# A change to a kernel

A Trainium2 kernel in raw Bass for eight cores. Each change is traced through the code before it is run; then its result is given, and at the end why.

## The inputs

From the reference program:

~~~python
D_MODEL = 1024
BATCH = 1
SEQ = 1024
DEPTH = 1
CHUNK = 64
EPS = 1e-6
SSM_HEADS = 16
SSM_HEAD_DIM = 64
SSM_WIDTH = SSM_HEADS * SSM_HEAD_DIM
SSM_GROUPS = 2
D_STATE = 128
SSM_CONV = 4
XBC_WIDTH = SSM_WIDTH + 2 * SSM_GROUPS * D_STATE
ATTN_HEADS = 16
KV_HEADS = 4
HEAD_DIM = 64
ATTN_WIDTH = ATTN_HEADS * HEAD_DIM
KV_WIDTH = KV_HEADS * HEAD_DIM
WINDOW = 128
WINDOW_CHUNKS = WINDOW // CHUNK
ROPE_DIMS = HEAD_DIM // 4
ROPE_THETA = 500000.0
MIX_WIDTH = SSM_WIDTH + ATTN_WIDTH
IN_WIDTH = SSM_WIDTH + XBC_WIDTH + SSM_HEADS + ATTN_WIDTH + 2 * KV_WIDTH
D_FF = 2816
FFN_CONV = 3
kernel_name = 'hymba_ssd_swa_sink_convglu_block'
_drawn_inputs = setup_inputs
def setup_inputs(seed: int = 0) -> dict:
    key = jax.random.key(seed)
    ks = jax.random.split(key, 20)
    f32 = jnp.float32
    x = jax.random.normal(ks[0], (BATCH, SEQ, D_MODEL), f32)
    offset = jax.random.randint(ks[1], (BATCH, 1), 0, 1024) * CHUNK
    positions = (offset + jnp.arange(SEQ)[None, :]).astype(jnp.int32)
    norm_mix = 1.0 + 0.02 * jax.random.normal(ks[2], (DEPTH, D_MODEL), f32)
    w_in = jax.random.normal(ks[3], (DEPTH, D_MODEL, IN_WIDTH), f32) * D_MODEL ** -0.5
    conv_w = jax.random.normal(ks[4], (DEPTH, SSM_CONV, XBC_WIDTH), f32) * SSM_CONV ** -0.5
    conv_b = 0.02 * jax.random.normal(ks[5], (DEPTH, XBC_WIDTH), f32)
    dt0 = jnp.exp(jax.random.uniform(ks[6], (DEPTH, SSM_HEADS), f32, np.log(1e-3), np.log(1e-1)))
    dt_bias = dt0 + jnp.log(-jnp.expm1(-dt0))
    a_log = jnp.log(jax.random.uniform(ks[7], (DEPTH, SSM_HEADS), f32, 1.0, 16.0))
    d_skip = 1.0 + 0.1 * jax.random.normal(ks[8], (DEPTH, SSM_HEADS), f32)
    ssm_norm = 1.0 + 0.02 * jax.random.normal(ks[9], (DEPTH, SSM_WIDTH), f32)
    q_norm = 1.0 + 0.02 * jax.random.normal(ks[10], (DEPTH, HEAD_DIM), f32)
    k_norm = 1.0 + 0.02 * jax.random.normal(ks[11], (DEPTH, HEAD_DIM), f32)
    sinks = 0.5 * jax.random.normal(ks[12], (DEPTH, ATTN_HEADS), f32)
    w_out = jax.random.normal(ks[13], (DEPTH, MIX_WIDTH, D_MODEL), f32) * MIX_WIDTH ** -0.5
    norm_ffn = 1.0 + 0.02 * jax.random.normal(ks[14], (DEPTH, D_MODEL), f32)
    w_ffn_in = jax.random.normal(ks[15], (DEPTH, D_MODEL, 2 * D_FF), f32) * D_MODEL ** -0.5
    ffn_conv_w = jax.random.normal(ks[16], (DEPTH, FFN_CONV, D_FF), f32) * FFN_CONV ** -0.5
    ffn_conv_b = 0.02 * jax.random.normal(ks[17], (DEPTH, D_FF), f32)
    w_ffn_out = jax.random.normal(ks[18], (DEPTH, D_FF, D_MODEL), f32) * D_FF ** -0.5
    return {'x': x, 'positions': positions, 'norm_mix': norm_mix, 'w_in': w_in,
            'conv_w': conv_w, 'conv_b': conv_b, 'dt_bias': dt_bias, 'a_log': a_log,
            'd_skip': d_skip, 'ssm_norm': ssm_norm, 'q_norm': q_norm, 'k_norm': k_norm,
            'sinks': sinks, 'w_out': w_out, 'norm_ffn': norm_ffn, 'w_ffn_in': w_ffn_in,
            'ffn_conv_w': ffn_conv_w, 'ffn_conv_b': ffn_conv_b, 'w_ffn_out': w_ffn_out}
def setup_inputs(seed=0):
    import zlib
    import numpy as np
    out = dict(_drawn_inputs(seed))
    spreads = {}
    factors = {'norm_mix': 2.829,
     'conv_b': 2.997,
     'ssm_norm': 4.523,
     'q_norm': 8.0,
     'k_norm': 8.0,
     'sinks': 8.0,
     'norm_ffn': 4.507,
     'ffn_conv_b': 6.382,
     'd_skip': 40.526}
    for name, (base, spread) in spreads.items():
        noise = np.random.default_rng([zlib.crc32(name.encode()), seed]).standard_normal(out[name].shape)
        drawn = base * np.exp(spread * noise) if base else spread * noise
        out[name] = __import__('jax').numpy.asarray(drawn.astype(out[name].dtype))
    for name, factor in factors.items():
        out[name] = (out[name] * factor).astype(out[name].dtype)
    return out
~~~

## The kernel

This version passes the check below. Parts that the changes do not touch are left out, as marked.

~~~python
from contextlib import ExitStack
import numpy as np
import concourse.bass as bass
from concourse import mybir
F32 = mybir.dt.float32
F32R = mybir.dt.float32r
I32 = mybir.dt.int32
ACT = mybir.ActivationFunctionType
ALU = mybir.AluOpType
AX = mybir.AxisListType
NCORES = 8
P = 128
L = 1024
D = 1024
NK = D // P
# ... lines 16 to 18 left out
SSM_H, SSM_P, SSM_G, STATE, SSM_CONV = 16, 64, 2, 128, 4
SSM_W = SSM_H * SSM_P
Q_H, KV_H, HD, CHUNK = 16, 4, 64, 64
# ... lines 22 to 29 left out
D_FF = 2816
NF = D_FF // P
FFN_CONV = 3
BIG = 1e30
OWN = L // NCORES
HALO = FFN_CONV - 1
NE = OWN + HALO
# ... lines 37 to 40 left out
NQ, QC0 = OWN + QPAD, L - OWN - QPAD
# ... lines 42 to 44 left out
NCHUNK = L // NCH
PRE_T = KEY0 // P
# ... lines 47 to 57 stand in the diff
    if _f < NF:
        FFN_ORDER.append(("gate", _f))
    if _f + GROUP < NF:
        FFN_ORDER.append(("value", _f + GROUP))
    if _f >= DOWN_LAG:
        FFN_ORDER.append(("down", _f - DOWN_LAG))
WINDOWS = [("k", 0), ("k", 1), ("v", 0), ("v", 1), ("C", 0), ("C", 1)] + [("q", n) for n in range(8)]
LATE_WINDOWS = [("z", n) for n in range(8)]
COLUMNS = {"k": (KEY0, NKEY), "v": (KEY0, NKEY), "C": (CC0, NC_), "q": (QC0, NQ), "z": (E0, NE)}
NPAIR = len(WINDOWS) // 2
PAIRS = (WINDOWS + LATE_WINDOWS)[::2]
BLOCKS = [("B", g) for g in range(SSM_G)] + [("x", j) for j in range(NK)]
UNITS = WINDOWS + BLOCKS + LATE_WINDOWS + [("attn", m) for m in range(NK)] + [("ssm", m) for m in range(NK)] + FFN_ORDER
# ... lines 71 to 73 left out
SPLIT = [UNIT[name] for name in BLOCKS] + [UNIT[name] for name in FFN_ORDER if name[0] != "gate"]
SPLIT_NO = {UNITS[u]: n for n, u in enumerate(SPLIT)}
NBUF = 3
def buf(n):
    return n % 2 if n < NB else (n - NB) % NBUF
# ... lines 79 to 85 left out
NVEC = _n
# ... lines 87 to 90 left out
NCST = _n
# ... lines 92 to 97 left out
class Chain:
    def __init__(self, eng, sem):
        self.eng, self.sem, self.n = eng, sem, 0
    def link(self, ins, meanwhile=lambda: None):
        ins.then_inc(self.sem, 1)
        self.n += 1
        meanwhile()
        self.eng.wait_ge(self.sem, self.n)
def over(ap, n):
    return ap.unsqueeze(1).to_broadcast([ap.shape[0], n, ap.shape[1]])
def each(ap, n):
    return ap.unsqueeze(2).to_broadcast([ap.shape[0], ap.shape[1], n])
def share(nc, ctx, *groups):
    size = lambda group: sum(-(-int(np.prod(shape[1:])) // 8) * 8 for _, shape, _ in group)
    most, out = max(size(g) for g in groups), {}
    for n, group in enumerate(groups):
        last = n == len(groups) - 1
        with ExitStack() as brief:
# ... lines 116 to 118 left out
            if last and size(group) < most:
                ctx.enter_context(nc.sbuf_tensor(f"rest_of_{group[0][0]}", [P, most - size(group)], F32))
    return out
def build():
# ... lines 123 to 133 left out
    sb = lambda name, shape, dt=F32: ctx.enter_context(nc.sbuf_tensor(name, shape, dt))
    sem = lambda name: ctx.enter_context(nc.semaphore(name))
    vec, cst = sb("vec_sb", [P, NVEC]), sb("cst_sb", [P, NCST])
# ... lines 137 to 145 left out
    xd = [sb(f"xd{n}", [P, NE]) for n in range(2)]
    CT = sb("CT", [P, SSM_G, NE])
    zy = sb("zy", [P, 2, NK, NE])
# ... lines 149 to 154 stand in the diff
    top, ntop, sink_arg, sink_exp, row_sum, inv = (sb(n, [P, 17]) for n in ("top", "ntop", "sink_arg", "sink_exp", "row_sum", "inv"))
# ... lines 156 to 161 stand in the diff
                  ("k_wide", [P, 8, HD], F32), ("craw", [P, 2, NC_], F32), ("cconv", [P, 2, NE], F32), ("rest_of_scan", [P, scan_size // 4], F32),
                  ("rest", [P, 2, NKEY], F32), ("qraw", [P, 8 * NQ], F32), ("turned", [P, 2, NKEY], F32), ("qsq", [P, 8 * NQ], F32)],
# ... lines 164 to 166 left out
    x_sb, aT, probT, ang, turns, wave, ksq, k_wide, craw, cconv, rest, qraw, turned, qsq = (
        late[n] for n in ("x_sb", "aT", "probT", "ang", "turns", "wave", "ksq", "k_wide", "craw", "cconv", "rest", "qraw", "turned", "qsq"))
# ... lines 169 to 184 stand in the diff
    x_sq = [sq.rearrange("p (k t) -> p k t", k=NK) for sq in (flat3(zy)[:, 0:NK * NCH], three["conv"][:, :, :].rearrange("p a b -> p (a b)"))]
    k_wave, q_wave = turns, rest[:, :, 0:NQ]
    first = share(nc, ctx, [("hT", [P, NK, 2, L], F32R)],
                  [(f"raw{s}", [P, D], F32) for s in range(EARLY_SLOTS, SLOTS)] + [("w_hi2", [P, D], F32R), ("w_lo2", [P, D], F32R)]
# ... lines 189 to 193 left out
    psum = lambda name, banks: ctx.enter_context(nc.psum_tensor(name, [P, banks, 512], F32))
    pa, pt, pu = psum("ps_proj", 4), psum("ps_turn", 2), psum("ps_attn", 2)
    ident, ones, upto, after, pair, half, fold = (cst[:, CST[n]] for n in ("ident", "ones", "upto", "after", "pair", "half", "fold"))
# ... lines 197 to 199 left out
    flat = lambda ap: ap.rearrange("p a b -> p (a b)")
# ... lines 201 to 216 left out
    decay_ps = pu[:, 1, 0:2 * NE]
# ... lines 218 to 228 left out
    vec_in, cst_in, pos_in, wdt_in, xe_in, out_stored = (sem(n) for n in ("vec_in", "cst_in", "pos_in", "wdt_in", "xe_in", "out_stored"))
    x_in = [sem(f"x_in{n}") for n in range(NCHUNK + 1)]
    raw_in = [sem(f"raw_in{n}") for n in range(SLOTS)]
    w_hi_done, w_lo_done, used, split_used, taken = (sem(n) for n in ("w_hi_done", "w_lo_done", "used", "split_used", "taken"))
    eps_set, x_squared, x_scaled, x_halved, x_summed, rms_done, rs_done, h_hi, h_lo, h_kept = (
        sem(n) for n in ("eps_set", "x_squared", "x_scaled", "x_halved", "x_summed", "rms_done", "rs_done", "h_hi", "h_lo", "h_kept"))
    vector_step, pool_step = sem("vector_step"), sem("pool_step")
    angles, waved = sem("angles"), sem("waved")
    k_sq, k_perm, k_ss, k_ms_done, k_widened, k_rs_turned, k_cos, k_done = (
        sem(n) for n in ("k_sq", "k_perm", "k_ss", "k_ms_done", "k_widened", "k_rs_turned", "k_cos", "k_done"))
    q_sq, q_perm, q_ss, q_ms_done, q_rs_done, q_cos, q_done = (
        sem(n) for n in ("q_sq", "q_perm", "q_ss", "q_ms_done", "q_rs_done", "q_cos", "q_done"))
    v_turned, v_done, c_conv, c_silu = (sem(n) for n in ("v_turned", "v_done", "c_conv", "c_silu"))
# ... lines 242 to 247 stand in the diff
        sem(n) for n in ("half_done", "pre_done", "conv_begun", "conv_done", "silu", "turned_x", "tile_read", "cb_mm", "st_mm", "st_copied"))
    spread_done, decay_mm, seg_done, w_exp, c_exp, W_done, Ce_done, xd_done, y_mm, y_done = (
        sem(n) for n in ("spread_done", "decay_mm", "seg_done", "w_exp", "c_exp", "W_done", "Ce_done", "xd_done", "y_mm", "y_done"))
    z_silu, gated, y_sq, e_added, e_summed, e_rms, e_rs_done, mixS_done = (
        sem(n) for n in ("z_silu", "gated", "y_sq", "e_added", "e_summed", "e_rms", "e_rs_done", "mixS_done"))
    attn_added, xn_done, xn_sq, h2_done, xn_turned, xnT_done = (
        sem(n) for n in ("attn_added", "xn_done", "xn_sq", "h2_done", "xn_turned", "xnT_done"))
    rs_turned, token_rs_done = sem("rs_turned"), sem("token_rs_done")
    h2_hi, h2_lo, value_copied, value_turned = (sem(n) for n in ("h2_hi", "h2_lo", "value_copied", "value_turned"))
    gate_read, cv_begun, cv_done, cv_silu, hidf_done, hid_hi, hid_lo, left_made, o_left, o_right = (
        sem(n) for n in ("gate_read", "cv_begun", "cv_done", "cv_silu", "hidf_done", "hid_hi", "hid_lo", "left_made", "o_left", "o_right"))
# ... lines 259 to 267 left out
    with ctx, nc.Block() as block:
        @block.sync
        def _(sp):
            def unit(u):
                if u == U_OUT:
                    sp.wait_ge(split_used, NB)
                    sp.dma_start(xe[:, :, :], xe_d).then_inc(xe_in, 16)
                if BEFORE[u] in SPLIT and slot(u) >= EARLY_SLOTS and u < U_OUT + SLOTS:
                    sp.wait_ge(split_used, NB)
# ... lines 277 to 288 left out
            sp.dma_start(cst[:, :], cst_d).then_inc(cst_in, 16)
# ... lines 290 to 302 left out
            for n in range(2):
                cols = slice(n * 512, (n + 1) * 512)
# ... lines 305 to 308 left out
        def _(act):
            def split_hi(n):
                wait_raw(act, SPLIT[n])
                if PRIOR[n] is not None:
                    act.wait_ge(split_used, PRIOR[n] + 1)
                nc.scalar.activation(w_hi[buf(n)][:, :], raw[slot(SPLIT[n])][:, :], ACT.Copy).then_inc(w_hi_done, 1)
# ... lines 315 to 336 left out
            def exps(a):
# ... lines 338 to 342 left out
                nc.scalar.activation(sink_exp[:, cs], sink_arg[:, cs], ACT.Exp).then_inc(exp_done, 1)
            def copy_probT(a):
                act.wait_ge(prob_turned, a + 1)
                n = 1 if a == 0 else 8
                nc.scalar.activation(probT[:, 0:n, :], marks[:, 0:n, :], ACT.Copy).then_inc(probT_done, 1)
# ... lines 348 to 360 left out
            def decay_exps(j):
# ... lines 362 to 364 left out
                nc.scalar.activation(W[j % 2][:, :, :, :], W[j % 2][:, :, :, :], ACT.Exp).then_inc(w_exp, 1)
                if j >= 2:
                    act.wait_ge(y_mm, j - 1)
                nc.scalar.activation(Ce[j % 2][:, :, :], two(decay_ps, NE), ACT.Exp).then_inc(c_exp, 1)
            def copy_cb(g):
                act.wait_ge(cb_mm, g + 1)
                nc.scalar.activation(cb[:, g], two(pt[:, 0, 0:2 * NE], NE), ACT.Copy).then_inc(st_copied, 1)
            def copy_state(j):
                act.wait_ge(st_mm, j + 1)
                nc.scalar.activation(S[:, j * P:(j + 1) * P], pt[:, 0, 0:STATE], ACT.Copy).then_inc(st_copied, 1)
            def conv_gate(f):
# ... lines 376 to 378 left out
                nc.scalar.activation(cv[f % 2][:, :], gate_sb[f % 2][:, HALO:], ACT.Identity, bias=one("ffn_b", f),
                                     scale=one("ffn_w", f * FFN_CONV + 2)).then_inc(cv_begun, 1)
            def silu_gate(f):
                act.wait_ge(cv_done, f + 1)
# ... lines 383 to 391 stand in the diff
                act.wait_ge(split_used, SPLIT_NO["value", max(v for v in range(NF) if VALUES[v][0] == g)] + 1)
                if g >= 2:
                    act.wait_ge(value_turned, g - 1)
                nc.scalar.activation(vsb[g % 2][:, 0:WIDTH[g]], pa[:, 2 + g % 2, 0:WIDTH[g]], ACT.Copy).then_inc(value_copied, 1)
            def copy_xnT(h):
                act.wait_ge(xn_turned, NK)
                nc.scalar.activation(xnT[:, h * 512:(h + 1) * 512], pu[:, h, :], ACT.Copy).then_inc(xnT_done, 1)
# ... lines 399 to 409 left out
            nc.scalar.activation(he[:, :, :], x_sb[:, chunk(0), :, NCH - NE:], ACT.Copy).then_inc(h_kept, 1)
# ... lines 411 to 414 left out
            act.wait_ge(taken, 1)
            nc.scalar.activation(ksq[:, :, :], kraw[:, :, :], ACT.Square).then_inc(k_sq, 1)
            for b in range(2 + NK):
# ... lines 418 to 426 left out
                if b == 1:
                    nc.scalar.activation(ea[:, :], vec[:, VEC["a_log"]], ACT.Exp)
                    act.wait_ge(dt_abs, 1)
                    nc.scalar.activation(t2[:, :, :], t2[:, :, :], ACT.Exp, scale=-1.0).then_inc(dt_exp, 1)
                    act.wait_ge(dt_one, 1)
                    nc.scalar.activation(t4[:, :, :], t3[:, :, :], ACT.Ln).then_inc(dt_ln, 1)
                    act.wait_ge(v_turned, 1)
                    nc.scalar.activation(vt[:, :, :], flat(pu[:, :, :])[:, 0:3 * KV_H * HD].rearrange("p (r c) -> p r c", r=3), ACT.Copy).then_inc(v_done, 1)
                if b == 3:
                    wait_used(act, UNIT["q", 7])
# ... lines 437 to 445 stand in the diff
                if b + 2 < NB:
                    split_hi(b + 2)
# ... lines 448 to 452 left out
            copy_state(6)
            silu_x(1 + NK)
# ... lines 455 to 463 stand in the diff
                nc.scalar.activation(zr[:, ks.start:ks.stop, :], yv[:, ks.start:ks.stop, :], ACT.Square).then_inc(y_sq, 1)
            split_hi(NB)
# ... lines 466 to 478 left out
            split_hi(NB + 4)
            copy_value(0)
            for f in range(NF):
                if f:
                    conv_gate(f)
# ... lines 484 to 505 stand in the diff
            def inverse_root(dst, src, n):
                c.link(nc.gpsimd.tensor_tensor(dst, src, power[:, 0:n], ALU.pow))
            def add_squares(ks):
                for k in ks:
                    c.link(nc.gpsimd.tensor_tensor(zr[:, 0, :], zr[:, 0, :], zr[:, k, :], ALU.add))
            def q_cosine(a):
                pool.wait_ge(taken, NPAIR)
                nc.gpsimd.tensor_tensor(by_block(qT[:, part_cols(a)], a), by_block(qraw[:, part_cols(a)], a), part_wave(a, 1), ALU.mult).then_inc(q_cos, 1)
# ... lines 514 to 520 stand in the diff
                nc.gpsimd.tensor_tensor(Ce[j % 2][:, :, :], Ce[j % 2][:, :, :], over(CT[:, g, :], 2), ALU.mult).then_inc(Ce_done, 1)
                if j + 2 < NK:
                    spread_acs(j + 2)
            def skip(j):
                pool.wait_ge(silu, j + 3)
                if j >= 2:
                    pool.wait_ge(y_done, j - 1)
# ... lines 528 to 534 stand in the diff
                    for dst, at, gain in ((k_wave, 0, "gk"), (q_wave, NKEY - NQ, "gq")):
                        nc.gpsimd.tensor_scalar(dst[:, 0], wave[:, 0, at:], one(gain + "_pair"), None, ALU.mult)
                        ins = nc.gpsimd.tensor_scalar(dst[:, 1], wave[:, 1, at:], one(gain), None, ALU.mult)
# ... lines 538 to 549 stand in the diff
                    pool.wait_ge(k_ms_done, 1)
                    inverse_root(k_rs[:, :], k_ms[:, :], 8)
                    nc.gpsimd.tensor_copy(k_wide[:, :, :], each(k_rs[:, :], HD)).then_inc(k_widened, 1)
# ... lines 553 to 568 left out
        def _(dve):
            c = Chain(dve, vector_step)
            def split_lo(n):
                dve.wait_ge(w_hi_done, n + 1)
                nc.vector.tensor_tensor(w_lo[buf(n)][:, :], raw[slot(SPLIT[n])][:, :], w_hi[buf(n)][:, :].bitcast(F32), ALU.subtract).then_inc(w_lo_done, 1)
# ... lines 574 to 585 left out
            def h_low(i, place):
                for h in range(2):
                    dve.wait_ge(h_hi, 2 * place + h + 1)
                    nc.vector.tensor_tensor(h_chunk(i, 1, k_half[h]), x_sb[:, chunk(i), k_half[h]], h_chunk(i, 0, k_half[h]).bitcast(F32), ALU.subtract).then_inc(h_lo, 1)
# ... lines 590 to 592 left out
            def take(p):
                kind, m = PAIRS[p]
                c0, cols = COLUMNS[kind]
                ps, norm = two(pair_bank(p)[:, 0:2 * cols], cols), rs_x[:, c0:c0 + cols]
                wait_used(dve, UNIT[kind, m + 1])
                if p == 0:
                    dve.wait_ge(rs_done, 1)
                if kind == "q":
                    halo = by_block(qraw[:, part_cols(0)], 0)[:, m:m + 2, :]
                    nc.vector.tensor_tensor(halo, ps[:, :, 0:QPAD], over(norm[:, 0:QPAD], 2), ALU.mult)
                    dst = qraw[:, part_at[1]:].rearrange("p (a m c) -> p m a c", a=2, m=8)[:, m:m + 2]
                    norm = norm[:, QPAD:].rearrange("p (a c) -> p a c", c=CHUNK).unsqueeze(1).to_broadcast([P, 2, 2, CHUNK])
                    src = ps[:, :, QPAD:].rearrange("p m (a c) -> p m a c", c=CHUNK)
                else:
                    dst = {"k": kraw, "v": vraw, "C": craw, "z": zr}[kind][:, m:m + 2, :]
                    src, norm = ps, over(norm, 2)
                nc.vector.tensor_tensor(dst, src, norm, ALU.mult).then_inc(taken, 1)
# ... lines 610 to 642 left out
            def c_convolve():
                dve.wait_ge(taken, 3)
                for g in range(SSM_G):
                    b = 2 + NK + g
                    c.link(nc.vector.tensor_scalar(cconv[:, g], craw[:, g, SSM_CONV:SSM_CONV + NE], tap(b, SSM_CONV - 1), one("conv_b", b), ALU.mult, ALU.add))
                    for j in range(SSM_CONV - 2, -1, -1):
                        ins = nc.vector.scalar_tensor_tensor(cconv[:, g], craw[:, g, 1 + j:1 + j + NE], tap(b, j), cconv[:, g], ALU.mult, ALU.add)
                        if j:
                            c.link(ins)
                ins.then_inc(c_conv, 1)
# ... lines 653 to 661 left out
            def probs(a):
# ... lines 663 to 666 left out
                nc.vector.tensor_tensor(prob_of[a], prob_of[a], each(inv[:, cs], P), ALU.mult).then_inc(prob_done, 1)
# ... lines 668 to 674 left out
            def decays_begin():
# ... lines 676 to 678 left out
                nc.vector.scalar_tensor_tensor(t2[:, :, :], t1[:, :, :], -1.0, t1[:, :, :], ALU.mult, ALU.max).then_inc(dt_abs, 1)
            def decays_end():
# ... lines 681 to 688 left out
                c.link(nc.vector.tensor_tensor(t4[:, :, :], t4[:, :, :], t3[:, :, :], ALU.mult))
                c.link(nc.vector.tensor_tensor(t4[:, :, :], t4[:, :, :], t2[:, :, :], ALU.mult))
                c.link(nc.vector.scalar_tensor_tensor(dt[:, :, :], t1[:, :, :], 0.0, t4[:, :, :], ALU.max, ALU.add))
                c.link(nc.vector.tensor_tensor(dt[:, :, :], dt[:, :, :], each(vec[:, VEC["valid"]], SSM_H), ALU.mult))
                c.link(nc.vector.tensor_tensor(dA[:, :, :], dt[:, :, :], over(ea[:, :], NT), ALU.mult))
                nc.vector.tensor_scalar(dA[:, :, :], dA[:, :, :], -1.0, None, ALU.mult).then_inc(dA_ready, 1)
# ... lines 695 to 703 stand in the diff
                if n:
                    dve.wait_ge(split_used, b + 1)
                else:
                    dve.wait_ge(half_done, b + 1)
                    if b:
                        dve.wait_ge(conv_done, b)
                cols = slice(n * 512, (n + 1) * 512)
                nc.vector.tensor_tensor(pre[:, SSM_CONV - 1 + cols.start:SSM_CONV - 1 + cols.stop], pa[:, n, :], rs_x[:, cols], ALU.mult).then_inc(pre_done, 1)
# ... lines 712 to 718 left out
            def read_b(g):
                dve.wait_ge(turned_x, g + 1)
                dve.wait_ge(k_cos, 1)
                nc.vector.tensor_copy(bt[:, :, g, :], tiles[:, 0:PRE_T, :]).then_inc(tile_read, 1)
# ... lines 723 to 731 left out
            def segments(j):
                dve.wait_ge(decay_mm, j + 1)
# ... lines 734 to 742 left out
            def mix_weights(j):
# ... lines 744 to 746 left out
                nc.vector.tensor_tensor(W[j % 2][:, :, :, :], W[j % 2][:, :, :, :], cb[:, g].unsqueeze(2).to_broadcast([P, 2, 2, NE]), ALU.mult).then_inc(W_done, 1)
            def y_add(j):
                dve.wait_ge(y_mm, j + 1)
                dve.wait_ge(xd_done, j + 1)
                nc.vector.tensor_tensor(yv[:, j, :], pu[:, 0, 0:NE], xd[j % 2][:, :], ALU.add).then_inc(y_done, 1)
# ... lines 752 to 757 left out
            def attn_add(m):
# ... lines 759 to 762 left out
                nc.vector.tensor_tensor(xn[:, m, :], pa[:, m % 4, 0:NE], xe[:, m, :], ALU.add).then_inc(attn_added, 1)
            def ssm_add(m):
                wait_used(dve, UNIT["ssm", m])
                c.link(nc.vector.tensor_tensor(ssm_part[m % 2][:, :], pa[:, m % 4, 0:NE], rs_e[0][:, :], ALU.mult))
                nc.vector.tensor_tensor(xn[:, m, :], ssm_part[m % 2][:, :], xn[:, m, :], ALU.add).then_inc(xn_done, 1)
            def read_gate(f):
                wait_used(dve, UNIT["gate", f])
                if f >= 2:
                    dve.wait_ge(cv_begun, f - 1)
                nc.vector.tensor_tensor(gate_sb[f % 2][:, :], pa[:, f % 2, 0:NE], rs_e[1][:, :], ALU.mult).then_inc(gate_read, 1)
# ... lines 773 to 780 left out
            def hidden(f):
                g, i = f // GROUP, f % GROUP
                dve.wait_ge(cv_silu, f + 1)
                dve.wait_ge(value_turned, g + 1)
                nc.vector.tensor_tensor(hidf[f % 2][:, :], cv[f % 2][:, :], pt[:, g % 2, i * P:(i + 1) * P], ALU.mult).then_inc(hidf_done, 1)
            def h2_low(m):
                dve.wait_ge(h2_hi, m + 1)
# ... lines 788 to 795 stand in the diff
            halve_x(1)
            h_low(1, 0)
            invert_rms(0)
            take(0)
# ... lines 800 to 819 left out
            take(6)
            invert_rms(3)
            for p in range(7, NPAIR):
                take(p)
            dve.wait_ge(rs_done, NCHUNK)
# ... lines 825 to 845 stand in the diff
                    dve.wait_ge(q_ss, 1)
                    nc.vector.tensor_scalar(q_ms[:, :], q_sums_ps, HD * EPS, None, ALU.add).then_inc(q_ms_done, 1)
# ... lines 848 to 866 left out
                    decays_begin()
# ... lines 868 to 877 stand in the diff
            dve.wait_ge(y_done, 7)
# ... lines 879 to 902 left out
            for f in range(NF):
# ... lines 904 to 906 left out
                    convolve_gate(f)
# ... lines 908 to 923 stand in the diff
            for n, (made, done) in enumerate(((left_made, o_left), (split_used, o_right))):
                cols = slice(n * 512, (n + 1) * 512)
                dve.wait_ge(made, len(SPLIT) if n else 1)
                nc.vector.scalar_tensor_tensor(o[:, cols], pu[:, n, :], token_rs[:, :], xnT[:, cols], ALU.mult, ALU.add).then_inc(done, 1)
        @block.tensor
        def _(pe):
            mm, turn = nc.tensor.matmul, nc.tensor.transpose
# ... lines 931 to 938 left out
            def windows(p):
                c0, n = COLUMNS[WINDOWS[2 * p][0]]
                if p >= 4:
                    pe.wait_ge(taken, p - 3)
# ... lines 943 to 946 left out
            def late_windows(p):
                m, i = PAIRS[p][1], p - NPAIR
                if i == 0:
                    pe.wait_ge(h_kept, 1)
                if i < 2:
                    pe.wait_ge(pre_done, 2 * NB - 1 + i)
                else:
                    pe.wait_ge(taken, p - 1)
                for n in range(2):
                    project(UNIT["z", m + n], pair_bank(p)[:, n * NE:(n + 1) * NE], lambda k: he[:, k, :])
# ... lines 957 to 965 left out
            def turn_v():
                pe.wait_ge(taken, 2)
# ... lines 968 to 973 left out
            def k_sums():
                pe.wait_ge(k_sq, 1)
                pe.wait_ge(rms_done, NCHUNK)
                for t in range(2):
                    for m in range(2):
                        at = t * 4 + m * 2
                        ins = mm(k_sums_ps[:, at:at + 2], ksq[:, m, t * P:(t + 1) * P], half, start=True, stop=True)
                ins.then_inc(k_ss, 1)
            def k_pairs():
                pe.wait_ge(v_done, 1)
                mm(pu[:, 1, :], pair, flat(kraw[:, :, :]), start=True, stop=True).then_inc(k_perm, 1)
            def turn_k_rs():
                pe.wait_ge(k_widened, 1)
                for t in range(2):
                    for m in range(2):
                        at = t * 4 + m * 2
                        ins = turn(pu[:, 0, m * NKEY + t * P:m * NKEY + (t + 1) * P], flat(k_wide[:, at:at + 2, :]), ident)
                ins.then_inc(k_rs_turned, 1)
# ... lines 992 to 997 stand in the diff
                pe.wait_ge(q_done, 1)
                for a in (1, 2):
                    for b in range(4):
                        at = stat_cols[a].start + b
                        mm(q_sums_ps[:, at:at + 5:4], qsq[:, part_at[a] + b * P:part_at[a] + (b + 1) * P], half, start=True, stop=True)
# ... lines 1003 to 1031 left out
            def values(a):
                pe.wait_ge(probT_done, a + 1)
                for s in range(2):
                    rows = slice(s * HD, (s + 1) * HD)
                    for m in range(2):
# ... lines 1037 to 1041 left out
                        for i in range(2):
                            at = (4 * m + 2 * i) * CHUNK
                            ins = mm(heads_out[rows, at:at + P], v, probT[:, 4 * s + 2 * m + i, :], start=True, stop=True)
                ins.then_inc(pv_mm, 1)
            def dt_chunk(i):
# ... lines 1047 to 1050 left out
                for k in range(NK):
                    rows = slice(k % 4 * 32, (k % 4 + 1) * 32)
                    ins = mm(pt[rows, c // 2, c % 2 * NCH:(c % 2 + 1) * NCH], wdt[:, k, :], x_sb[:, c, k, :], start=k < 4, stop=k >= 4)
                ins.then_inc(dt_mm, 1)
            def turn_dt():
                pe.wait_ge(dt_copied, 1)
# ... lines 1057 to 1069 stand in the diff
                n += SSM_H
                mm(ps[0:SSM_H, n:n + P], cols(PRE_T, PRE_T + 1), upto, start=True, stop=True)
                mm(ps[0:SSM_H, n + P:n + 2 * P], cols(PRE_T + 1, NT), upto, start=True, stop=False)
                mm(ps[0:SSM_H, n + P:n + 2 * P], cols(PRE_T, PRE_T + 1), ones, start=False, stop=True).then_inc(sums, 1)
            def block_half(b, n):
# ... lines 1075 to 1079 left out
                else:
                    pe.wait_ge(taken, 5 + n)
                for wt, part_ in PASSES:
                    if wt == "lo" and n == 0:
                        pe.wait_ge(w_lo_done, b + 1)
                    for k in range(NK):
# ... lines 1086 to 1100 stand in the diff
            def b_times_c(g):
                pe.wait_ge(tile_read, g + 1)
                pe.wait_ge(c_silu, 1)
                for t in range(2):
                    ins = mm(pt[:, 0, t * NE:(t + 1) * NE], conv[g % 2][:, KEY0 + t * P:KEY0 + (t + 1) * P], CT[:, g, :], start=True, stop=True)
# ... lines 1106 to 1112 left out
            def repeat_decays(j):
                pe.wait_ge(spread_done, j + 1)
                if j:
                    pe.wait_ge(seg_done, j)
# ... lines 1117 to 1123 stand in the diff
                pe.wait_ge(st_copied, j + 3)
                if j:
# ... lines 1126 to 1128 left out
                for h in range(2):
                    rows = slice(h * SSM_P, (h + 1) * SSM_P)
                    ps = pu[rows, 0, 0:NE]
# ... lines 1132 to 1135 left out
            def sum_tokens(n):
                pe.wait_ge(e_added, n + 1)
                mm(e_sums, ones, zr[:, 0, :], start=True, stop=True).then_inc(e_summed, 1)
            def attn_out(m):
                if m < 4:
                    pe.wait_ge(aT_done, 3)
                    pe.wait_ge(taken, len(PAIRS) - 1 + min(m, 1))
# ... lines 1143 to 1154 left out
            def turn_xn(m):
                pe.wait_ge(xn_done, m + 1)
                turn(pu[:, m // 4, (m % 4) * P:(m % 4 + 1) * P], xn[:, m, HALO:], ident).then_inc(xn_turned, 1)
            def gate(f):
# ... lines 1159 to 1163 left out
            def value(v):
# ... lines 1165 to 1182 left out
                ins.then_inc(split_used, 1)
# ... lines 1184 to 1194 left out
            def down(f):
                n_ = SPLIT_NO["down", f]
                pe.wait_ge(w_lo_done, n_ + 1)
                pe.wait_ge(hid_lo, f + 1)
                if f == 0:
                    pe.wait_ge(xnT_done, 2)
                last = f == NF - 1
# ... lines 1202 to 1208 stand in the diff
            windows(0)
# ... lines 1210 to 1222 left out
            for p in range(6, NPAIR):
                windows(p)
# ... lines 1225 to 1236 stand in the diff
                    for a in range(3):
                        q_pairs(a)
                if b in (4, 6, 8):
                    scores((b - 4) // 2)
                if b in (5, 7, 9):
# ... lines 1242 to 1248 stand in the diff
                if b >= 4:
# ... lines 1250 to 1255 stand in the diff
                    q_sums()
                if b in (5, 7, 9):
# ... lines 1258 to 1265 stand in the diff
            late_windows(NPAIR + 3)
            state(7)
# ... lines 1268 to 1296 left out
def constants():
    cst = np.zeros((P, NCST), np.float32)
# ... lines 1299 to 1312 left out
def kernel(x, positions, norm_mix, w_in, conv_w, conv_b, dt_bias, a_log, d_skip, ssm_norm, q_norm, k_norm, sinks, w_out,
# ... lines 1314 to 1324 left out
    for kind, n in UNITS:
        cols = slice(n * P, (n + 1) * P)
        if kind == "q":
            units.append(by_rows(w_in[:, Q0 + head_cols[cols]]))
        elif kind in first_col:
# ... lines 1330 to 1350 left out
    cw, cb = arr(conv_w)[0].reshape(SSM_CONV, NBX, P), arr(conv_b)[0].reshape(NBX, P)
# ... lines 1352 to 1370 left out
    cst = constants()
# ... lines 1372 to 1374 left out
    for core in range(NCORES):
# ... lines 1376 to 1387 left out
~~~

## The check

Each version is built for the chip and then run in the instruction-level simulator with its race detector on. The run must end, and the outputs must be finite and agree with the reference within bounds. A version can fail by a data race, a semaphore race, a deadlock, NaN or inf, wrong values, a read of memory that it has not written, or a refusal by the build. The simulator fills memory that was never written with NaN and refuses most reads of bytes that still belong to an earlier tile. The race detector takes semaphore waits and drains, with what follows from them, as order. Queue order serves between TensorE's matmuls and transposes, except in the row-tile case below; on another engine it does not order a compute instruction's write after an earlier compute instruction's read, whatever the distance. It also counts as data races, when nothing orders them, two engines on one PSUM bank and 32-partition quadrant, reads included; two matmuls from different row tiles of one tiling mode into one bank and quadrant; and two Pool instructions in which different Q7 cores both read or both write the same 16 partitions, the cores being counted from each operand's start partition. A wait on an engine's compute instruction covers its earlier compute instructions. Most reads of SBUF or PSUM bytes last written under another tensor's name are refused, padding included.

## Change 1, to the kernel above

~~~diff
--- before.py
+++ after.py
@@ -47,11 +47,13 @@
 NBX = 2 * SSM_G + NK
 EARLY_SLOTS = 8
 SLOTS = 18
+LOW_ROW = 32
+SPREAD = LOW_ROW + SSM_H
 GROUP = 4
 NG = -(-NF // GROUP)
 WIDTH = [min(GROUP, NF - g * GROUP) * P for g in range(NG)]
 VALUES = [(g, i) for g in range(NG) for i in range(WIDTH[g] // P)]
-DOWN_LAG = 2
+DOWN_LAG = 3
 TAIL = NF - 1 - GROUP
 FFN_ORDER = [("gate", 0)] + [("value", i) for i in range(GROUP + 1)]
 for _f in range(1, NF + DOWN_LAG):
@@ -149,6 +151,7 @@
     he, yv = zy[:, 0], zy[:, 1]
     flat3 = lambda ap: ap[:, :, :, :].rearrange("p a b c -> p (a b c)")
     token_rs = sb("token_rs", [P, 1])
+    power_one = sb("unit", [P, 1])
     eps, power = sb("eps", [P, 1]), sb("power", [P, 17])
     k_ms, k_rs, q_ms, q_rs = sb("k_ms", [P, 8]), sb("k_rs", [P, 8]), sb("q_ms", [P, 17]), sb("q_rs", [P, 17])
     nsink = sb("nsink", [P, 9])
@@ -156,6 +159,7 @@
     t1, t2, t3, t4 = (sb(f"dt_{n}", [P, NT, SSM_H]) for n in range(4))
     dt, dA, wx, ea = sb("dt_sb", [P, NT, SSM_H]), sb("dA", [P, NT, SSM_H]), sb("wx", [P, NT, SSM_H]), sb("ea", [P, SSM_H])
     nacs = sb("nacs", [P, 2, SSM_H])
+    ones_r = sb("ones_r", [P, P], F32R)
     scan_size = 2 * NT * P + 2 * 4 * NE + 2 * 2 * NE
     late = share(nc, ctx, [("x_sb", [P, NCHUNK, NK, NCH], F32)],
                  [("ang", [P, NKEY], F32), ("turns", [P, 2, NKEY], F32), ("wave", [P, 2, NKEY], F32), ("ksq", [P, 2, NKEY], F32),
@@ -169,16 +173,17 @@
     xall, W, Ce, prob = ([late[f"{n}{i}"] for i in range(2)] for n in ("xall", "W", "Ce", "prob"))
     three = share(nc, ctx,
                   [("pre", [P, SSM_CONV - 1 + L], F32), ("conv", [P, 2, L], F32), ("bt", [P, PRE_T, SSM_G, STATE], F32),
-                   ("cb", [P, SSM_G, 2, NE], F32), ("S", [P, SSM_W], F32), ("acsD0", [P, 2, NE], F32), ("acsD1", [P, 2, NE], F32),
-                   ("acsT", [SSM_H, NE], F32)],
+                   ("cb", [P, SSM_G, 2, NE], F32), ("S", [P, SSM_W], F32), ("acsD0", [P, 2, NE], F32R), ("acsD1", [P, 2, NE], F32R),
+                   ("acsT", [P, NE], F32R)],
                   [("h2", [P, NK, NE], F32), ("gate0", [P, NE], F32), ("gate1", [P, NE], F32), ("ssm_part0", [P, NE], F32),
                    ("ssm_part1", [P, NE], F32), ("cv0", [P, OWN], F32), ("cv1", [P, OWN], F32), ("hidf0", [P, OWN], F32), ("hidf1", [P, OWN], F32)]
-                  + [(f"hid{n}", [P, 2, OWN], F32R) for n in range(2)] + [("o", [P, D], F32), ("h2s", [P, NK, 2, OWN], F32R)]
+                  + [(f"hid{n}", [P, 2, OWN], F32R) for n in range(DOWN_LAG)] + [("o", [P, D], F32), ("h2s", [P, NK, 2, OWN], F32R)]
                   + [(f"vsb{n}", [P, GROUP * P], F32) for n in range(2)])
     pre, bt, cb, S, acsT, h2, o, h2s = (three[n] for n in ("pre", "bt", "cb", "S", "acsT", "h2", "o", "h2s"))
     conv = [three["conv"][:, n, :] for n in range(2)]
-    acsD, gate_sb, ssm_part, cv, hidf, hid, vsb = ([three[f"{n}{i}"] for i in range(2)]
-                                                   for n in ("acsD", "gate", "ssm_part", "cv", "hidf", "hid", "vsb"))
+    acsD, gate_sb, ssm_part, cv, hidf, vsb = ([three[f"{n}{i}"] for i in range(2)]
+                                              for n in ("acsD", "gate", "ssm_part", "cv", "hidf", "vsb"))
+    hid = [three[f"hid{i}"] for i in range(DOWN_LAG)]
     before_b = bt[:, :, :, :].rearrange("p t g n -> p (t g n)")
     kraw, vraw = (before_b[:, n * 2 * NKEY:(n + 1) * 2 * NKEY].rearrange("p (m t) -> p m t", m=2) for n in range(2))
     posi, dtT = S[:, 0:NKEY].bitcast(I32), conv[1]
@@ -242,6 +247,7 @@
     dt_mm, dt_copied, dt_turned, dt_abs, dt_exp, dt_one, dt_ln, dA_ready, sums, r_exp, acs_done = (
         sem(n) for n in ("dt_mm", "dt_copied", "dt_turned", "dt_abs", "dt_exp", "dt_one", "dt_ln", "dA_ready",
                          "sums", "r_exp", "acs_done"))
+    rest_sums, ones_set = sem("rest_sums"), sem("ones_set")
     s_mm, ntop_done, exp_done, prob_done, prob_turned, probT_done, pv_mm, aT_done = (
         sem(n) for n in ("s_mm", "ntop_done", "exp_done", "prob_done", "prob_turned", "probT_done", "pv_mm", "aT_done"))
     half_done, pre_done, conv_begun, conv_done, silu, turned_x, tile_read, cb_mm, st_mm, st_copied = (
@@ -383,9 +389,9 @@
                 nc.scalar.activation(cv[f % 2][:, :], cv[f % 2][:, :], ACT.Silu).then_inc(cv_silu, 1)
             def hidden_high(f):
                 act.wait_ge(hidf_done, f + 1)
-                if f >= 2:
-                    act.wait_ge(split_used, SPLIT_NO["down", f - 2] + 1)
-                nc.scalar.activation(hid[f % 2][:, 0], hidf[f % 2][:, :], ACT.Copy).then_inc(hid_hi, 1)
+                if f >= DOWN_LAG:
+                    act.wait_ge(split_used, SPLIT_NO["down", f - DOWN_LAG] + 1)
+                nc.scalar.activation(hid[f % DOWN_LAG][:, 0], hidf[f % 2][:, :], ACT.Copy).then_inc(hid_hi, 1)
             def h2_high(m):
                 nc.scalar.activation(h2s[:, m, 0, :], xn[:, m, HALO:], ACT.Copy, scale=one("g_ffn", m)).then_inc(h2_hi, 1)
             def copy_value(g):
@@ -437,9 +443,9 @@
                     nc.scalar.activation(qsq[:, :], qraw[:, :], ACT.Square).then_inc(q_sq, 1)
                 if b in (5, 7, 9):
                     copy_probT((b - 5) // 2)
-                if b == 1:
-                    act.wait_ge(sums, 1)
-                    nc.scalar.activation(t4[:, 0:PRE_T, :], pt[:, 1, 0:PRE_T * SSM_H].rearrange("p (t h) -> p t h", h=SSM_H), ACT.Exp).then_inc(r_exp, 1)
+                if b == 2:
+                    act.wait_ge(rest_sums, 1)
+                    nc.scalar.activation(t4[:, 0:PRE_T, :], pa[:, 2, 0:PRE_T * SSM_H].rearrange("p (t h) -> p t h", h=SSM_H), ACT.Exp).then_inc(r_exp, 1)
                 if b in (4, 6, 8):
                     exps((b - 4) // 2)
                 conv_begin(b)
@@ -455,9 +461,8 @@
             decay_exps(7)
             act.wait_ge(taken, len(PAIRS))
             nc.scalar.activation(zr, zr, ACT.Silu).then_inc(z_silu, 1)
+            copy_state(7)
             for n, ks in enumerate((range(NK - 1), range(NK - 1, NK))):
-                if n:
-                    copy_state(7)
                 act.wait_ge(gated, n + 1)
                 for k in ks:
                     gained(mixS, yv, "g_ssm", k, mixS_done)
@@ -484,22 +489,22 @@
                 if f < TAIL:
                     split_hi(SPLIT_NO["value", f + 1 + GROUP])
                 elif f == TAIL:
+                    split_hi(SPLIT_NO["down", f - 2])
+                else:
                     split_hi(SPLIT_NO["down", f - 1])
-                elif f < NF - 1:
-                    split_hi(SPLIT_NO["down", f])
                 if (f + 1) % GROUP == 0 and f + 1 < NF:
                     copy_value((f + 1) // GROUP)
                 if f == 2:
                     act.wait_ge(rs_turned, 1)
                     nc.scalar.activation(token_rs[:, :], rs_ps[:, 0:1], ACT.Copy).then_inc(token_rs_done, 1)
                 silu_gate(f)
-                if f and f < TAIL:
-                    split_hi(SPLIT_NO["down", f - 1])
+                if 2 <= f < TAIL:
+                    split_hi(SPLIT_NO["down", f - 2])
                 hidden_high(f)
                 if f == TAIL:
+                    split_hi(SPLIT_NO["down", f - 1])
+                if f == NF - 1:
                     split_hi(SPLIT_NO["down", f])
-                if f == NF - 2:
-                    split_hi(SPLIT_NO["down", f + 1])
         @block.gpsimd
         def _(pool):
             c = Chain(pool, pool_step)
@@ -514,7 +519,7 @@
             def spread_acs(j):
                 if j >= 2:
                     pool.wait_ge(decay_mm, j - 1)
-                nc.gpsimd.tensor_tensor(acsD[j % 2][0:SSM_H, :, :], over(acsT[:, :], 2), each(cst[0:SSM_H, 2 * j:2 * j + 2], NE), ALU.mult).then_inc(spread_done, 1)
+                nc.gpsimd.tensor_tensor(acsD[j % 2][0:SPREAD, :, :], over(acsT[0:SPREAD, :].bitcast(F32), 2), each(fold[0:SPREAD, 2 * j:2 * j + 2], NE), ALU.mult).then_inc(spread_done, 1)
             def scan_step(j):
                 g = j // (NK // SSM_G)
                 pool.wait_ge(c_exp, j + 1)
@@ -528,7 +533,8 @@
                 nc.gpsimd.tensor_scalar(xd[j % 2][:, :], conv[j % 2][:, E0:], one("dskip", j), None, ALU.mult).then_inc(xd_done, 1)
             c.link(nc.gpsimd.memset(power[:, :], -0.5))
             for n in range(2):
-                c.link(nc.gpsimd.memset(acsD[n][:, :, :], 0.0))
+                c.link(nc.gpsimd.memset(acsD[n][:, :, :].bitcast(F32), 0.0))
+            c.link(nc.gpsimd.memset(acsT[:, :].bitcast(F32), 0.0))
             for b in range(2 + NK):
                 if b == 1:
                     pool.wait_ge(waved, 1)
@@ -538,12 +544,12 @@
                     c.link(ins)
                     nc.gpsimd.tensor_tensor(kT[:, :, :], kraw[:, :, :], over(k_wave[:, 1, :], 2), ALU.mult).then_inc(k_cos, 1)
                 if b == 2:
+                    for a in range(3):
+                        q_cosine(a)
+                if b == 3:
                     pool.wait_ge(acs_done, 1)
                     spread_acs(0)
                     spread_acs(1)
-                if b == 3:
-                    for a in range(3):
-                        q_cosine(a)
                 if b >= 3:
                     scan_step(b - 3)
                 if b == 0:
@@ -695,9 +701,12 @@
             def decay_sums():
                 at = PRE_T * SSM_H
                 dve.wait_ge(r_exp, 1)
-                nc.vector.tensor_scalar(nacs[:, :, :], pt[:, 1, at:at + 2 * SSM_H].rearrange("p (t h) -> p t h", h=SSM_H), -1.0, None, ALU.mult)
+                dve.wait_ge(sums, 1)
+                nc.vector.tensor_scalar(nacs[:, :, :], pa[:, 2, at:at + 2 * SSM_H].rearrange("p (t h) -> p t h", h=SSM_H), -1.0, None, ALU.mult)
                 at += 2 * SSM_H + 2 * P - NE
-                nc.vector.tensor_copy(acsT[:, :], pt[0:SSM_H, 1, at:at + NE]).then_inc(acs_done, 1)
+                acs = pa[0:SSM_H, 2, at:at + NE]
+                c.link(nc.vector.tensor_copy(acsT[0:SSM_H, :], acs))
+                nc.vector.tensor_tensor(acsT[LOW_ROW:SPREAD, :], acs, acsT[0:SSM_H, :].bitcast(F32), ALU.subtract).then_inc(acs_done, 1)
                 nc.vector.tensor_copy(wx[:, PRE_T:, :], dt[:, PRE_T:, :])
                 c.link(nc.vector.tensor_tensor(wx[:, 0:PRE_T, :], t4[:, 0:PRE_T, :], dt[:, 0:PRE_T, :], ALU.mult))
             def take_half(b, n):
@@ -788,8 +797,10 @@
                 nc.vector.tensor_tensor(h2s[:, m, 1, :], h2[:, m, HALO:], h2s[:, m, 0, :].bitcast(F32), ALU.subtract).then_inc(h2_lo, 1)
             def hidden_low(f):
                 dve.wait_ge(hid_hi, f + 1)
-                nc.vector.tensor_tensor(hid[f % 2][:, 1], hidf[f % 2][:, :], hid[f % 2][:, 0].bitcast(F32), ALU.subtract).then_inc(hid_lo, 1)
+                nc.vector.tensor_tensor(hid[f % DOWN_LAG][:, 1], hidf[f % 2][:, :], hid[f % DOWN_LAG][:, 0].bitcast(F32), ALU.subtract).then_inc(hid_lo, 1)
             nc.vector.memset(eps[:, :], EPS).then_inc(eps_set, 1)
+            c.link(nc.vector.memset(power_one[:, :], 1.0))
+            nc.vector.tensor_copy(ones_r[:, :], power_one[:, :].to_broadcast([P, P])).then_inc(ones_set, 1)
             scale_x(0)
             halve_x(0)
             scale_x(1)
@@ -825,21 +836,21 @@
             dve.wait_ge(dt_mm, NCHUNK)
             nc.vector.tensor_tensor(dtT, flat(pt[:, :, :]), rs_x[:, :], ALU.mult).then_inc(dt_copied, 1)
             for b in range(2 + NK):
+                if b == 3:
+                    decay_sums()
                 take_half(b, 0)
                 if b == 1:
+                    c_convolve()
                     decays_end()
-                    c_convolve()
                 if b == 2:
                     k_finish()
                 if b == 3:
                     for a in range(3):
                         q_finish(a)
-                if b == 1:
-                    decay_sums()
-                take_half(b, 1)
                 if b == 0:
                     dve.wait_ge(k_ss, 1)
                     nc.vector.tensor_scalar(k_ms[:, :], k_sums_ps, 1.0 / HD, EPS, ALU.mult, ALU.add).then_inc(k_ms_done, 1)
+                take_half(b, 1)
                 if b in (1, 2):
                     read_b(b - 1)
                 if b == 3:
@@ -868,10 +879,10 @@
                 if b + 2 < NB:
                     split_lo(b + 2)
             take(NPAIR)
+            take(NPAIR + 1)
             segments(7)
-            take(NPAIR + 1)
+            y_add(6)
             mix_weights(7)
-            y_add(6)
             take(NPAIR + 2)
             read_x(7)
             take(NPAIR + 3)
@@ -908,16 +919,16 @@
                 if f < TAIL:
                     split_lo(SPLIT_NO["value", f + 1 + GROUP])
                 elif f == TAIL:
+                    split_lo(SPLIT_NO["down", f - 2])
+                else:
                     split_lo(SPLIT_NO["down", f - 1])
-                elif f < NF - 1:
+                hidden(f)
+                if 2 <= f < TAIL:
+                    split_lo(SPLIT_NO["down", f - 2])
+                if f == TAIL:
+                    split_lo(SPLIT_NO["down", f - 1])
+                if f == NF - 1:
                     split_lo(SPLIT_NO["down", f])
-                hidden(f)
-                if f and f < TAIL:
-                    split_lo(SPLIT_NO["down", f - 1])
-                if f == TAIL:
-                    split_lo(SPLIT_NO["down", f])
-                if f == NF - 2:
-                    split_lo(SPLIT_NO["down", f + 1])
             hidden_low(NF - 1)
             dve.wait_ge(token_rs_done, 1)
             dve.wait_ge(xnT_done, 2)
@@ -992,6 +1003,7 @@
             def q_pairs(a):
                 pe.wait_ge(taken, NPAIR)
                 pe.wait_ge(k_done, 1)
+                pe.wait_ge(acs_done, 1)
                 mm(pair_ps[a], pair, qraw[:, part_cols(a)], start=True, stop=True).then_inc(q_perm, 1)
             def q_sums():
                 pe.wait_ge(q_sq, 1)
@@ -1057,13 +1069,17 @@
                 for t in range(NT):
                     ins = mm(pt[:, 0, t * SSM_H:(t + 1) * SSM_H], dtT[:, t * P:(t + 1) * P], fold, start=True, stop=True)
                 ins.then_inc(dt_turned, 1)
-            def sum_decays():
+            def sum_decays(part):
                 cols = lambda t0, t1: dA[:, t0:t1, :].rearrange("p t h -> p (t h)")
-                ps, n = pt[:, 1, :], PRE_T * SSM_H
-                pe.wait_ge(dA_ready, 1)
-                mm(ps[:, 0:n], after, cols(0, PRE_T), start=True, stop=False)
-                for t in range(1, PRE_T):
-                    mm(ps[:, 0:n - t * SSM_H], ones, cols(t, PRE_T), start=False, stop=t == PRE_T - 1)
+                ps, n = pa[:, 2, :], PRE_T * SSM_H
+                if not part:
+                    pe.wait_ge(dA_ready, 1)
+                    pe.wait_ge(taken, NPAIR)
+                    mm(ps[:, 0:n], after, cols(0, PRE_T), start=True, stop=False)
+                    for t in range(1, PRE_T):
+                        ins = mm(ps[:, 0:n - t * SSM_H], ones, cols(t, PRE_T), start=False, stop=t == PRE_T - 1)
+                    ins.then_inc(rest_sums, 1)
+                    return
                 mm(ps[:, n:n + 2 * SSM_H], upto, cols(PRE_T, NT), start=True, stop=False)
                 n += SSM_H
                 mm(ps[:, n:n + SSM_H], ones, cols(PRE_T, PRE_T + 1), start=False, stop=True)
@@ -1086,15 +1102,12 @@
                         ins = mm(pa[:, n, :], weights[wt][:, k * P:(k + 1) * P], hT[:, k, part_, n * 512:(n + 1) * 512],
                                  start=k == 0 and wt == "hi" and part_ == 0, stop=k == NK - 1 and wt == "lo")
                 ins.then_inc(split_used if n else half_done, 1)
-                if (b, n) == (1, 1):
-                    sum_decays()
             def turn_block(b):
                 pe.wait_ge(silu, b + 1)
                 if b:
                     pe.wait_ge(st_copied, b)
                 else:
-                    pe.wait_ge(acs_done, 1)
-                    pe.wait_ge(r_exp, 1)
+                    pe.wait_ge(dt_abs, 1)
                 for t in range(PRE_T if b < 2 else NT):
                     ins = turn(tiles[:, t, :], conv[b % 2][:, t * P:(t + 1) * P], ident)
                 ins.then_inc(turned_x, 1)
@@ -1117,7 +1130,8 @@
                     pe.wait_ge(c_exp, j)
                 else:
                     pe.wait_ge(k_done, 1)
-                mm(decay_ps, ones, flat(acsD[j % 2][:, :, :]), start=True, stop=True).then_inc(decay_mm, 1)
+                    pe.wait_ge(ones_set, 1)
+                mm(decay_ps, ones_r[:, :], flat(acsD[j % 2][:, :, :]), start=True, stop=True).then_inc(decay_mm, 1)
             def scan_out(j):
                 pe.wait_ge(W_done, j + 1)
                 pe.wait_ge(Ce_done, j + 1)
@@ -1202,7 +1216,7 @@
                 parts = [(n, o_) for n in range(3) for o_ in range(2)]
                 for n, o_ in sorted(parts, key=lambda part_: part_[1]) if last else parts:
                     tok, w = ((0, w_hi), (0, w_lo), (1, w_hi))[n]
-                    ins = mm(pu[:, o_, :], hid[f % 2][:, tok], w[buf(n_)][:, o_ * 512:(o_ + 1) * 512], start=f == 0 and n == 0, stop=last and n == 2)
+                    ins = mm(pu[:, o_, :], hid[f % DOWN_LAG][:, tok], w[buf(n_)][:, o_ * 512:(o_ + 1) * 512], start=f == 0 and n == 0, stop=last and n == 2)
                     if last and n == 2 and o_ == 0:
                         ins.then_inc(left_made, 1)
                 ins.then_inc(split_used, 1)
@@ -1225,12 +1239,16 @@
             pe.wait_ge(h_lo, 2 * NCHUNK)
             for b in range(2 + NK):
                 block_half(b, 0)
+                if b == 0:
+                    k_sums()
                 if b == 1:
                     turn_v()
                 if b == 2:
                     turn_k_rs()
                 if b in (2, 3):
                     b_times_c(b - 2)
+                if b == 2:
+                    sum_decays(0)
                 if b >= 4:
                     state(b - 4)
                 if b == 3:
@@ -1242,7 +1260,6 @@
                     turn_probs((b - 5) // 2)
                 block_half(b, 1)
                 if b == 0:
-                    k_sums()
                     turn_dt()
                 if b == 1:
                     k_pairs()
@@ -1250,6 +1267,8 @@
                     scan_out(b - 4)
                 if b >= 1:
                     turn_block(b - 1)
+                if b == 2:
+                    sum_decays(1)
                 if b >= 3:
                     repeat_decays(b - 3)
                 if b == 3:
@@ -1258,8 +1277,8 @@
                     values((b - 5) // 2)
             late_windows(NPAIR)
             state(6)
+            late_windows(NPAIR + 1)
             repeat_decays(7)
-            late_windows(NPAIR + 1)
             scan_out(6)
             late_windows(NPAIR + 2)
             turn_block(9)
~~~

### Trace

1. Hunks in order.
   - Constants: `LOW_ROW` 32, `SPREAD` 48, `DOWN_LAG` 2→3.
   - New SBUF: `unit`, `ones_r` (F32R). `acsD` and `acsT` become F32R, with `acsT` on 128 partitions. `hid` gets three buffers.
   - New semaphores `rest_sums`, `ones_set`.
   - ACT: `hidden_high` rotates over three. The `r_exp` read moves from b=1, `pt[:,1]` to b=2, `pa[:,2]`. `copy_state(7)` is earlier and the split order is new.
   - Pool: `spread_acs` covers 48 rows, `acsT` gets a memset, and `q_cosine` and `spread_acs` swap iterations.
   - DVE: `decay_sums` makes a high and a low part from `pa[:,2]` and moves to b=3. `c_convolve` precedes `decays_end`. `k_ms` moves. `ones_r` is made. The tail and splits are reordered.
   - PE: `q_pairs` waits on `acs_done`. `sum_decays` is split in two. `turn_block(0)` waits on `dt_abs` in place of `acs_done` and `r_exp`. `ones_r` feeds the decay matmul. `k_sums` and `repeat_decays(7)` move.

2. FFN order with lag 3. `FFN_ORDER` gives value 0..5, value 6, then value 7, down 0, and so on up to value 21, down 14, down 15..21. The ACT splits: f=2 makes value 7 then down 0; f=16 makes value 21 then down 14; f=17 makes down 15 then 16; f=18, 19, 20 make 17, 18, 19; f=21 makes 20 and 21. DVE matches. Every split appears once and in `SPLIT` order.

3. Could the tail splits deadlock? Down 21 reuses the buffer of down 18, which needs `hid_lo` 19. That comes before `hidden(21)` on DVE. `hidden_high(21)` waits for down 18 as well, and 21 % 3 = 18 % 3 = 0, so the slot is the right one. Down 16 at f=17 reuses the buffer of value 21, which PE issues after gate 17. No cycle appears.

4. `acsT` contents. Pool zeroes all 128 rows through `c.link` before its loop. DVE writes rows 0:16 and 32:48 at b=3, after `k_finish` at b=2. That path needs the turned `k_rs`, hence `k_widened`, which Pool gives after the memset; the waiting line inside `k_finish` is left out. Rows 16:32 stay zero, so `fold` there contributes nothing. Rows 32:48 of `fold` must repeat rows 0:16. Its use on the four 32-row groups of `dtT` in `turn_dt` agrees with that.

5. Operands. The low subtraction has one PSUM input, `acs`, and one SBUF input, both at partition 0, with its output at 32. The Trainium skill's PSUM page permits one PSUM tensor input. Pool's `spread_acs` reads only SBUF, with all operands starting at partition 0, so each Q7 core stays in its own 16 partitions. `acsD` rows 48:128 were zeroed. The high and low parts together keep the precision of the decay sums through the F32R matmul. `ones_r` is written by DVE and PE waits for `ones_set` before its first read.

6. Waits around the new `decay_sums`. DVE at b=3 waits for `r_exp` and `sums` before `take_half(3,0)`. `rest_sums` comes from PE b=2, after `b_times_c(0)`, which needs `tile_read` 1 from DVE b=1 and `c_silu` 1. `turn_block(0)` needs `dt_abs`, DVE's last read of the turned dt in `pt`. `sums` needs PE `turn_block(1)`, which waits for `silu` 2 and `st_copied` 1. None of these needs DVE b=3, so no deadlock appears.

7. Accumulation in bank `pa[:,2]`. Part 0 opens with `after` over `n = PRE_T*16` columns and finishes before part 1. Part 1's `start=True` clears the written bits of the bank, but the finished part 0 data stays. The next matmul adds onto columns just written. The values are right.

8. Who else touches `pa[:,2]`? Part 0 waits `taken` ≥ `NPAIR`, so the window pairs have been read. `block_half` uses banks 0 and 1. `q_pairs` now waits on `acs_done`, which follows both DVE reads and, through DVE's `r_exp` wait, ACT's read.

9. Is ACT's read ordered against part 1? ACT at b=2 runs `act.wait_ge(rest_sums, 1)` and then reads `pa[:, 2, 0:PRE_T * SSM_H]`. `rest_sums` rises at the end of part 0. PE then runs `block_half(2,1)`, `turn_block(1)` and `sum_decays(1)`, whose first matmul writes the same bank over all quadrants. In the printed text, part 1 has no wait of its own: `pe.wait_ge(dA_ready, 1)` and the `taken` wait are inside `if not part`. The old version had a single `sums`, so ACT read only after every matmul into the bank.

10. Can another wait close it? `turn_block(1)` waits `silu` ≥ 2 and `st_copied` ≥ 1. These are `silu_x(1)` and `copy_cb(0)` on ACT. They cover the exp only if one of them is issued after it in iteration 2; their call sites are left out. The tail runs `copy_state(6)`, `silu_x(1 + NK)`, `decay_exps(7)`, which reads like the opening of an iteration 10. The nine lines left out before `if b == 1` could hold such an opening. In that arrangement both come before the exp. The old explicit `pe.wait_ge(r_exp, 1)` is removed and nothing printed takes its place on PE before part 1. DVE's `r_exp` wait is at b=3, too late to help.

11. What the overlap costs. The columns are disjoint, but the Trainium skill's PSUM page makes a TensorE write and a ScalarE read of one bank and quadrant a collision whatever the columns. `block_half(2,1)` probably gives ACT time, yet duration is not order for the race detector.

12. Remaining places. `k_sums` before the second half needs `k_sq`, issued before ACT's loop. `copy_state(7)` needs only `state(7)`, which does not depend on `gated`. `y_add(6)` before `mix_weights(7)` frees `pu` bank 0 and depends on `scan_out(6)`, which needs only W 6. `repeat_decays(7)` after the late window delays only `segments(7)`, and `take(NPAIR + 1)` now precedes that. These hold.

13. Weighing. The splits, rotations and zeroed rows hold. The one access without a printed closing line is PE's part 1 write to `pa[:,2]` against ACT's exp read of that bank. Only the unseen position of `silu_x` or `copy_cb` could order it. The forecast is a PSUM bank race there, with real uncertainty.

Verdict before the run: it fails with a data race (chance of passing: 45 in 100).

### Result

The version failed with a data race.

~~~text
PsumBankConflict: PSUM bank conflict (core 0): PE WRITE(ps_proj) and the earlier Activation READ(ps_proj) both use PSUM bank 2, partitions 0-31, and nothing orders them: the earlier instruction is Activation instruction #38 and engine PE is only synchronized with Activation instructions through #37.
Prior Instruction I-366 : ACT Activation out=[dt.float32@dt_3_set:[[128, 128], [1, 96]]] in=[dt.float32@ps_proj_set+1024:[[2048, 128], [1, 96]], 0, 1, 0] func=ActivationFunctionType.Exp  update:S[r_exp]++1
Current Instruction I-2370 :  PE Matmult out=[dt.float32@ps_proj_set+1120:[[2048, 128], [1, 32]]] in=[dt.float32@dA_set+96:[[128, 128], [1, 32]], dt.float32@cst_sb_set+256:[[918, 128], [1, 128]]] start_tensor_calc=True stop_tensor_calc=False tile_size=(128, 128) tile_position=(0, 0) 
~~~

## Trying a fix

Steps 9 to 11 found it. Activation #38, I-366, is the exp over 96 columns of `pa[:, 2]`; I-2370, at offset 1120 = 1024 + 96, is part 1's first matmul. PE is synchronized only through #37, so part 1 needs its own wait for `r_exp`.

~~~diff
--- before.py
+++ after.py
@@ -1081,4 +1081,5 @@
                     ins.then_inc(rest_sums, 1)
                     return
+                pe.wait_ge(r_exp, 1)
                 mm(ps[:, n:n + 2 * SSM_H], upto, cols(PRE_T, NT), start=True, stop=False)
                 n += SSM_H
~~~

The wait puts ACT's read of bank 2 before every part 1 matmul. ACT's exp needs only `rest_sums`, which PE raises before `block_half(2, 1)`, and `turn_block(1)` already needs `silu` 2, so no cycle is likely. `r_exp` rises once, and no memory is added. The remaining risk is a second fault behind this one, in moved calls such as `k_sums` or `copy_state(7)` whose neighbours are left out. Chance of passing: 77 in 100.

The patched version passed the check.

The patched version passed, which confirms that the wait closes the conflict and forms no cycle; it was not run on a chip. The patch cures the fault and gives up the overlap of part 1 with ACT's Exp. "ACT's exp needs only `rest_sums`" is too strong: ACT's earlier instructions precede it in the queue, some of them on left-out lines.

## Why change 1 failed

The deciding rule is on the Trainium skill's page "PSUM — Partial Sum Buffer": a TensorE write and a ScalarE read may not meet in one bank and quadrant, whatever the columns. By that page a chip would be harmed when they overlap in time, with `PSUM_COLLISION` and wrong read data.

Before the change the single `sums` came after the last matmul of the group, so ACT read only after all of its writes, and `turn_block(0)` waited for `r_exp` before later writes to `pt`.

The trace in hindsight. The forecast was right, and step 9 decided it. The message settles step 10's doubt, which rested on left-out lines.

Step 6, "DVE's last read of the turned dt in `pt`": the printed `dt_abs` instruction reads `t1`. A wait on it covers DVE's earlier reads of `pt`, but that of the turned dt is on left-out lines.

Step 8, "both DVE reads": `decay_sums` reads the bank three times, for `nacs`, the copy and the subtraction.

Step 12, "needs only W 6": `scan_out(6)` waits for `W_done` 7, `Ce_done` 7 and `st_copied` 9. "delays only `segments(7)`": `decay_exps(7)` also reads `decay_ps`.

Step 4's order through `k_finish` rested on left-out lines.

To carry over. When one group of PSUM matmuls is split so that another engine reads the first part early, check that the later part, still writing that bank and quadrant, is ordered after that read, by its own wait or by one that implies it, even when its columns are disjoint.
